# A change to a kernel

A Trainium2 kernel in Tile. Each change is traced through the code before it is run; then its result is given, and at the end why.

## The inputs

From the reference program:

~~~python
D_MODEL = 1024
BATCH = 1
SEQ = 2048
DEPTH = 1
DEC_BATCH = 8
DEC_SEQ = 8
PAST_LEN = 8192
PAGE_SIZE = 128
HEAD_DIM = 64
N_ATT_HEADS = 8
N_KV_HEADS = 4
Q_PER_KV = N_ATT_HEADS // N_KV_HEADS
D_ATT = N_ATT_HEADS * HEAD_DIM
D_KV = N_KV_HEADS * HEAD_DIM
ROT_DIM = HEAD_DIM // 4
ROPE_THETA = 500000.0
DILATED_GROUPS = ((128, 1), (512, 4), (2048, 16))
MAX_WINDOW = max(w for w, _ in DILATED_GROUPS)
ATT_BLOCK = 128
ATT_SCALE = HEAD_DIM ** -0.5
NEG_BIG = -1e30
SSM_HEAD_DIM = 64
N_SSM_HEADS = 8
D_SSM = N_SSM_HEADS * SSM_HEAD_DIM
SSM_GROUPS = 2
HEADS_PER_SSM_GROUP = N_SSM_HEADS // SSM_GROUPS
D_STATE = 128
CONV_WIDTH = 4
SSD_CHUNK = 128
D_XBC = D_SSM + 2 * SSM_GROUPS * D_STATE
D_MIX = D_ATT + D_SSM
IN_SPLITS = (D_ATT, D_ATT + D_KV, D_ATT + 2 * D_KV, D_ATT + 2 * D_KV + D_SSM,
             D_ATT + 2 * D_KV + D_SSM + D_XBC)
D_IN_PROJ = D_ATT + 2 * D_KV + D_SSM + D_XBC + N_SSM_HEADS
D_FF = 4 * D_MODEL
RMS_EPS = 1e-5
~~~

The reference program's inputs, by name, type and shape:

~~~text
x_prompt: float32 [1, 2048, 1024]
x_sample: float32 [8, 8, 1024]
cache_k: float32 [1, 8, 2048, 4, 64]
cache_v: float32 [1, 8, 2048, 4, 64]
state_conv: float32 [1, 8, 3, 1024]
state_ssm: float32 [1, 8, 8, 64, 128]
w_in: float32 [1, 1024, 2568]
w_out: float32 [1, 1024, 1024]
conv_w: float32 [1, 4, 1024]
conv_b: float32 [1, 1024]
dt_bias: float32 [1, 8]
a_log: float32 [1, 8]
d_skip: float32 [1, 8]
ssm_norm: float32 [1, 512]
norm_mix: float32 [1, 1024]
norm_mlp: float32 [1, 1024]
w_up: float32 [1, 1024, 4096]
w_down: float32 [1, 4096, 1024]
norm_final: float32 [1024]
~~~

## The kernel

This version passes the check below. Parts that the changes do not touch are left out, as marked.

~~~python
from contextlib import ExitStack
import numpy as np
import concourse.bass as bass
import concourse.bass_isa as bass_isa
import concourse.tile as tile
from concourse import mybir
F32 = mybir.dt.float32
F32R = mybir.dt.float32r
AF = mybir.ActivationFunctionType
ALU = mybir.AluOpType
AX = mybir.AxisListType
PSUM = bass.MemoryType.PSUM
DRAM = bass.MemoryType.DRAM
P = 128
D = 1024
KT = D // P
S = 2048
NB = 8
BS = 256
DB, DT = 8, 8
DS = 32
NH, NKV, HD = 8, 4, 64
NV = NKV * HD + 8
SB = 512
NSB = S // SB
NEG = -1e30
EPS = 1e-5
FF = 4096
NC = S // P
NEWP = 1280
GR = 4
XQ = 6
NBX = BS + DS
GW = 4
XG = 3
STEP = (None, 0, 2, 4, 5, 7, 8, 10, 12, 13, 15, 15, 15, 15, 15, 15)
LATE = 6
NBC = 2
# ... lines 39 to 47 stand in the diff
WORK = ('', 'sb', 'ba', 'b')
LEAD = 4
COPY = 4
def plan(*legs):
    out, slot, done = [0] * 64, 0, 0
    for slots, n in legs:
        for i in range(slots):
            out[slot + i] = done + (i + 1) * n // slots
        slot, done = slot + slots, done + n
    return out[:slot] + [done] * (64 - slot)
PLAN = (plan((10, 10), (46, 48)), plan((38, 48), (18, 26)), plan((56, 48)))
OG = 3
AQ = ('xn', 'ac', 'o3', 'z', 'xz')
FUP = 2
TAIL = 4
YS = 3
MERGE = True
SQB = 1
HSB = 2
AMB = 4
WRB = 4
# ... lines 69 to 76 left out
class K:
    pass
# ... lines 79 to 87 left out
def build(nc, tc, ctx, I, O, dbg=None, stop=None):
    dbg = dbg or {}
    k = K()
    k.steps = []
    dq = lambda g: nc.scalar if g in AQ else nc.sync
    cp = ctx.enter_context(tc.tile_pool(name="const", bufs=1))
    dr = ctx.enter_context(tc.tile_pool(name="scr", bufs=1, space=DRAM))
# ... lines 95 to 101 left out
    g_mix = cp.tile([P, KT], F32, name="g_mix")
# ... lines 103 to 105 left out
    k_s = [dr.tile([NKV, HD, 2, 2, SB], F32, name=f"k_s{s}") for s in range(2)]
    qs_s = dr.tile([NH, HD, DB * DT], F32, name="qs_s")
    ks_s = dr.tile([NKV, HD, DB * DT], F32, name="ks_s")
    v3_s = dr.tile([S, 3, NKV, P], F32, name="v3_s")
    v_s, dv1_s, dv2_s = (v3_s[:, j] for j in range(3))
    xz_s = dr.tile([12, P, S], F32, name="xz_s")
    xzs_s = dr.tile([12, P, DB * DT], F32, name="xzs_s")
    o12_s = dr.tile([NKV, P, NSB, 2 * SB], F32, name="o12_s")
    o3_s = dr.tile([NKV, P, NSB * 2, 16, 32], F32, name="o3_s")
    den_s = [dr.tile([NKV, NSB, 2 * SB], F32, name=f"den_s{j}") for j in range(3)]
    p1x = ExitStack()
    wp = p1x.enter_context(tc.tile_pool(name="w", bufs=1, reuse_waits="tile", side="right"))
# ... lines 118 to 130 left out
    pn = K()
# ... lines 132 to 136 left out
    def load_w(src, pool=None, rp=None, after=None):
        if rp is None:
            raw = yp.tile([P, 4 * NBX], F32, tag="xq", name="raw", bufs=XQ)[:, :D].rearrange("p (k m) -> p k m", k=KT)
        else:
            raw = gp.tile([P, KT, P], F32, tag=rp, name="raw")
        nc.sync.dma_start(raw, src)
        pl, nb = (pool, 2) if pool else (wp, GW)
        hi = pl.tile([P, KT, P], F32R, tag="wh", name="wh", bufs=nb)
        lo = pl.tile([P, KT, P], F32R, tag="wl", name="wl", bufs=nb)
        behind(split(nc, hi, lo, raw), after)
        return hi, lo
    def mm3(ps, wh, wl, xh, xl, n, m=None):
        for kk in range(KT):
# ... lines 150 to 153 left out
            k.zl = nc.tensor.matmul(ps, wl(kk), xh(kk), start=False, stop=kk == KT - 1)
        return f
    def rstd(pool, ss, n, scale, extra=None, ps=None, o=0):
# ... lines 157 to 168 left out
        for (t0, t1, w) in [(0, 2, P)] + [(t, t + 1, w) for t, w in cut[2:]]:
            k.rc = nc.vector.tensor_scalar(rc[:w, t0:t1], ps[:w, z + t0:z + t1], scale, EPS, op0=ALU.mult, op1=ALU.add)
            nc.gpsimd.tensor_tensor(rc[:w, t0:t1], rc[:w, t0:t1], half_neg[:w].to_broadcast([w, t1 - t0]), op=ALU.pow)
# ... lines 172 to 176 left out
    g1x = ExitStack()
    gp = g1x.enter_context(tc.tile_pool(name="g1", bufs=1, reuse_waits="tile"))
    pa = g1x.enter_context(tc.tile_pool(name="pa", bufs=3, space=PSUM, reuse_waits="tile"))
    px1 = g1x.enter_context(tc.tile_pool(name="px1", bufs=1, space=PSUM, reuse_waits="tile"))
# ... lines 181 to 201 left out
    def prep_x(i):
# ... lines 203 to 206 left out
        for q in range(4):
            sq = gp.tile([P, 2 * NBX], F32, tag="sq", name="sq", bufs=SQ1).rearrange("p (a n) -> p a n", a=2)[:, :, :n]
            nc.scalar.activation(sq, xr[q], AF.Square)
            if q == 0:
                eng.tensor_tensor(ss, sq[:, 0], sq[:, 1], op=ALU.add)
            else:
                for kk in range(2):
                    eng.tensor_tensor(ss, ss, sq[:, kk], op=ALU.add)
        rs = rstd(gp, ss, n, 1.0 / D, None, px1.tile([P, 512], F32, tag="r", name="ps_r", bufs=2))
        xn_t[i] = []
        for q in range(4):
            xq = gp.tile([P, 2, 2, NBX], F32R, tag="xq", name="xq", bufs=8)[:, :, :, :n]
            for kk in range(2):
                nc.vector.scalar_tensor_tensor(xr[q][:, kk], xr[q][:, kk], g_mix[:, 2 * q + kk:2 * q + kk + 1], rs,
                                               op0=ALU.mult, op1=ALU.mult)
            k.px = split(nc, xq[:, 0], xq[:, 1], xr[q])
            dq('xn').dma_start(xn_s[i][q], xq.bitcast(F32))
            xn_t[i].append(xq)
    rawz = [gp.tile([P, 4 * NBX], F32, tag="xq", name="rawz", bufs=8)[:, :D].rearrange("p (k m) -> p k m", k=KT)
            for _ in range(4)]
    wz = [[gp.tile([P, KT, P], F32R, tag=f"z{j}", name=f"wz{j}", bufs=4) for j in range(2)] for _ in range(4)]
# ... lines 228 to 235 left out
    for m in range(2, 6):
        wq.append(load_w(I["wqk"][m], gp if m >= 4 else None, f"st{m}", k.px))
    wvh, wvl = [], []
    rawv = [gp.tile([P, 4, NBX], F32, tag="xr", name="rawv", bufs=3)[:, :, :NV] for _ in range(2)]
# ... lines 240 to 249 left out
    for i in range(NB):
# ... lines 251 to 254 left out
        if half == 0:
            for m in range(6):
                stage[m] = gp.tile([P, 2, SB], F32R, tag=f"st{m}", name=f"st{m}")
# ... lines 258 to 262 left out
        def qk_part():
            for m in range(6):
# ... lines 265 to 285 left out
                if m < 4:
                    if m == 0:
                        nc.vector.tensor_tensor(t1, t1, sw, op=ALU.add)
# ... lines 289 to 293 left out
                    if i < 2:
                        qsm = gp.tile([P, DS], F32, tag="qsm", name="qsm", bufs=2)
                        nc.scalar.activation(qsm, src[:, BS:], AF.Copy, scale=0.125)
                        if m == 0:
                            for h2 in range(2):
                                dq('qs').dma_start(qs_s[:, 8 * h2:8 * h2 + 8, ssl], qsm[64 * h2:64 * h2 + 64])
                        else:
                            dq('qs').dma_start(qs_s[:, 16 * m:16 * m + 16, ssl], qsm)
                    if half == 1:
                        sg = stage[m].bitcast(F32)
                        if m == 0:
                            for h2 in range(2):
                                dq('q').dma_start(q_s[s // 2][:, 8 * h2:8 * h2 + 8, s % 2], sg[64 * h2:64 * h2 + 64])
                        else:
                            for h in range(NH):
                                dq('q').dma_start(q_s[s // 2][h, 16 * m:16 * m + 16, s % 2], sg[16 * h:16 * h + 16])
                else:
                    kf = gp.tile([P, NBX], F32, tag="kf", name="kf", bufs=2)[:, :n]
                    j = m - 4
                    if m == 4:
                        for r0 in (0, 64):
                            nc.vector.tensor_tensor(kf[r0:r0 + 32], t1[r0:r0 + 32], sw[r0:r0 + 32], op=ALU.add)
# ... lines 316 to 321 left out
                    dq('kT').dma_start(O["kT"][j, :, i * BS:(i + 1) * BS], kf[:, :BS])
                    if i < 2:
                        ks = kf[:, BS:]
                        if m == 4:
                            for h2 in range(2):
                                dq('qs').dma_start(ks_s[:, 8 * h2:8 * h2 + 8, ssl], ks[64 * h2:64 * h2 + 32])
                                dq('qs').dma_start(ks_s[2 * h2:2 * h2 + 2, 16:32, ssl], ks[64 * h2 + 32:64 * h2 + 64])
                        else:
                            dq('qs').dma_start(ks_s[:, 32:64, ssl], ks)
                    if half == 1:
                        sg = stage[m].bitcast(F32)
                        if m == 4:
                            for h2 in range(2):
                                for g in range(NKV):
                                    r0 = 64 * h2 + 8 * g
                                    dq('k').dma_start(k_s[s // 2][g, 8 * h2:8 * h2 + 8, s % 2], sg[r0:r0 + 8])
                                for e in range(2):
                                    r0 = 64 * h2 + 32 + 16 * e
                                    dq('k').dma_start(k_s[s // 2][2 * h2 + e, 16:32, s % 2], sg[r0:r0 + 16])
                        else:
                            for g in range(NKV):
                                dq('k').dma_start(k_s[s // 2][g, 32:64, s % 2], sg[32 * g:32 * g + 32])
        def v_part():
# ... lines 345 to 347 left out
            for (o, p0, mrows, c) in tiles:
# ... lines 349 to 351 left out
                for kk in range(KT):
# ... lines 353 to 355 left out
                    nc.tensor.matmul(ps, xl, wvh[kk // 2][:, kk % 2], start=False, stop=kk == KT - 1)
# ... lines 357 to 359 left out
                if c == NC:
                    dq('vs').dma_start(O["vnew"][pv], vf[:, :NV - 8])
                    continue
                rows = slice(c * P, (c + 1) * P)
                v4 = vf[:, :NV - 8].rearrange("p (g d) -> p g d", g=NKV)
                dq('vO').dma_start(O["v"][rows], vf[:, :NV - 8])
                v_t[c] = v4
                vhl = gp.tile([P, 3, NKV, 2, HD], F32R, tag="vhl", name="vhl", bufs=2)
                nj = 1 + (c >= 1) + (c >= 4)
                for j, back in enumerate((0, 1, 4)[:nj]):
                    src = v4
                    if back:
                        src = gp.tile([P, NKV, HD], F32, tag="dv", name="dv", bufs=2)
                        nc.gpsimd.tensor_tensor(src, v_t[c - back], v4, op=ALU.subtract)
                    split(nc, vhl[:, j, :, 0], vhl[:, j, :, 1], src)
                dq('v3').dma_start(v3_s[rows, :nj].rearrange("t j g d -> t j (g d)"),
                                  vhl[:, :nj].rearrange("p j g h d -> p j (g h d)").bitcast(F32))
        def z_part(i):
            n, xn = nblk(i), xn_t.pop(i)
            for m in range(4):
# ... lines 380 to 385 left out
                dq('z').dma_start(xz_s[8 + m, :, i * BS:(i + 1) * BS], ev[:, :BS])
                if i < 2:
                    dq('z').dma_start(xzs_s[8 + m, :, i * DS:(i + 1) * DS], ev[:, BS:])
# ... lines 389 to 396 left out
    room = [[gp.tile([P, 4, NBX], F32, tag="xr", name="small", bufs=3).rearrange("p k n -> p (k n)"), 0] for _ in range(2)]
# ... lines 398 to 403 left out
    ac_s = dr.tile([NC, 8, P], F32, name="ac_s")
    acs_s = dr.tile([8, 64], F32, name="acs_s")
    dtb = gp.tile([P, 8], F32, name="dtb")
    behind(nc.sync.dma_start(dtb, I["dtb"].to_broadcast([P, 8])), k.gate)
    Aneg = gp.tile([P, 8], F32, name="Aneg")
    behind(nc.sync.dma_start(Aneg, I["alog"].to_broadcast([P, 8])), k.gate)
# ... lines 410 to 424 left out
    nc.vector.tensor_tensor(x_, dt_all, dtb[:, None, :].to_broadcast([P, NC + 1, 8]), op=ALU.add)
# ... lines 426 to 429 left out
    nc.vector.tensor_scalar(w_, e_, 2.0, None, op0=ALU.add)
    nc.vector.reciprocal(w_, w_)
# ... lines 432 to 436 left out
    for n in (15, 13, 11, 9, 7, 5, 3):
        nc.vector.scalar_tensor_tensor(fl(q_), fl(q_), 1.0 / n, fl(t_), op0=ALU.add, op1=ALU.mult)
    nc.vector.scalar_tensor_tensor(fl(q_), fl(q_), 1.0, fl(w_), op0=ALU.add, op1=ALU.mult)
    nc.vector.tensor_scalar(x_, x_, 0.0, None, op0=ALU.max)
    nc.vector.scalar_tensor_tensor(fl(dtv), fl(q_), 2.0, fl(x_), op0=ALU.mult, op1=ALU.add)
    dA = small([P, NC + 1, 8])
    nc.vector.tensor_tensor(dA, dtv, Aneg[:, None, :].to_broadcast([P, NC + 1, 8]), op=ALU.mult)
# ... lines 444 to 460 left out
    nc.vector.tensor_tensor(dAm, dA[:64, NC][:, None, :].to_broadcast([64, DB, 8]),
                            bmask[:, :, None].to_broadcast([64, DB, 8]), op=ALU.mult)
# ... lines 463 to 474 left out
    dq('ac').dma_start(ac_s.rearrange("c h t -> (c h) t"), acT)
# ... lines 476 to 479 left out
    dq('ac').dma_start(acs_s, acTs)
    g1x.close()
    yp = p1x.enter_context(tc.tile_pool(name="g2", bufs=1, reuse_waits="tile", side="right"))
    pg = p1x.enter_context(tc.tile_pool(name="pg", bufs=2, space=PSUM, reuse_waits="tile", side="right"))
    if stop == "g1":
        p1x.close()
# ... lines 486 to 489 left out
    hp = ctx.enter_context(tc.tile_pool(name="hst", bufs=1))
    atx = ExitStack()
    at = atx.enter_context(tc.tile_pool(name="at", bufs=1, reuse_waits="tile"))
    atqx = ExitStack()
    atq = atqx.enter_context(tc.tile_pool(name="atq", bufs=1, reuse_waits="tile"))
    pb = atx.enter_context(tc.tile_pool(name="pb", bufs=2, space=PSUM, reuse_waits="tile"))
    m1 = at.tile([P, SB], mybir.dt.uint8, name="m1")
    m2 = at.tile([P, SB], mybir.dt.uint8, name="m2")
    m3 = at.tile([P, 2 * NSB, 1, 32], F32, name="m3")
# ... lines 499 to 506 left out
    nc.vector.tensor_copy(rows_r[:, 0:96], zeros[:, 0:96])
    nc.vector.tensor_copy(rows_r[:, 96:128], ones_r.bitcast(F32)[:, 0:32])
    nc.vector.tensor_copy(rows_r[:, 128:224], zeros[:, 0:96])
    def bank1(ps):
        return ps.rearrange("p (h z b) -> p h z b", h=2, z=16)
    def bank2(ps):
        return ps.rearrange("p (h m r b) -> p h m r b", h=2, m=4, r=2)
    def bank3(ps):
        return ps.rearrange("p (a z b) -> p a z b", a=8, z=2)
    def flat(a):
        return a.rearrange("p h z b -> p (h z b)")
    def half3(a, zh):
        return a.rearrange("p (h z b) -> p h (z b)", h=2, z=16)[:, :, 256 * zh:256 * zh + 256]
    def chunk1(a, c):
        return a[:, :, :, 8 * c:8 * c + 8]
    def chunk2(a, r):
        return a.rearrange("p h (m r) b -> p h m r b", r=4)[:, :, :, r]
    def pair2(a, half):
        return a.rearrange("p h (m r) b -> p (h m) (r b)", r=4)[:, :, 64 * half:64 * half + 64]
    class G:
        pass
# ... lines 528 to 533 stand in the diff
            G_.qt, G_.kA, G_.kB = qt, kA, kB
        for sj in parts:
            ss = slice(2 * sj, 2 * sj + 2)
            for hl in range(2):
                sl = slice(64 * hl, 64 * hl + 64)
                for h_, kt in enumerate((kA, kB)):
                    nc.sync.dma_start(kt[sl, 2 * sj * SB:2 * (sj + 1) * SB].rearrange("p (s c) -> p s c", s=2).bitcast(F32),
                                      k_s[sj][g, :, :, h_])
                for j in range(2):
                    nc.sync.dma_start(qt[sl, ss, j].rearrange("p s z b -> p s (z b)").bitcast(F32), q_s[sj][2 * g + j, :, :, hl])
        return G_
    def qk(G_, ps, items):
        first = True
        for (ksl, mv, ov) in items:
            for kt in (G_.kA, G_.kB):
                k.mm = nc.tensor.matmul(ov, kt[:, ksl], mv, start=first, stop=False, skip_group_check=True)
                first = False
    def att_qk3(G_):
        G_.S3 = [at.tile([P, NSB, 2, 8, 32], F32, tag="S3", name="S3", bufs=4) for _ in range(2)]
        G_.S3v = [t.rearrange("p s h z b -> p (s h) z b") for t in G_.S3]
        q3 = G_.qt.rearrange("p s h z b -> p (s h) z b")
        for z0 in range(0, 16, 2):
            ps = pb.tile([P, 512], F32, tag="qk", name="ps_qk3", bufs=3)
            qk(G_, ps, [(slice(z0 + e, S, 16), q3[:, :, z0 + e], bank3(ps)[:, :, e]) for e in range(2)])
            nc.vector.tensor_tensor(G_.S3v[z0 // 8][:, :, z0 % 8:z0 % 8 + 2], bank3(ps),
                                    m3.to_broadcast([P, 2 * NSB, 2, 32]), op=ALU.add)
    def att_a(G_, g, s):
        T = G()
        T.g, T.s = g, s
        rows = slice(s * SB, (s + 1) * SB)
        qv = G_.qt[:, s]
        T.A = []
# ... lines 566 to 606 left out
        T.V1 = at.tile([P, 4, P], F32R, tag="V1", name="V1", bufs=VB)
        T.V2 = at.tile([P, 4, P], F32R, tag="V2", name="V2", bufs=VB)
        T.dV1 = at.tile([P, 4, P], F32R, tag="dV1", name="dV1", bufs=VB)
        T.dV2 = at.tile([P, 4, P], F32R, tag="dV2", name="dV2", bufs=VB)
# ... lines 611 to 622 left out
        T.M = at.tile([P, 2 * SB], F32, tag="w4", name="M", bufs=W4)
        nc.vector.tensor_tensor(T.M, flat(T.A[0]), flat(T.A[1]), op=ALU.max)
# ... lines 625 to 637 left out
    def att_b(G_, T):
        g, s = T.g, T.s
        psd = pb.tile([P, 512], F32, tag="den", name="ps_den", bufs=1)
        for n, A in enumerate(T.A):
# ... lines 642 to 649 left out
        for grp, A in enumerate(T.A):
            V, dV = (T.V1, T.dV1) if grp == 0 else (T.V2, T.dV2)
            for half in range(2):
# ... lines 653 to 688 left out
                else:
                    ov = pair2(O12, half)
                    nc.vector.tensor_tensor(ov, ov, ps.rearrange("p (a b) -> p a b", a=8), op=ALU.add)
        dq('o12L' if g == 3 and s == 3 else 'o12').dma_start(o12_s[g, :, s], flat(O12))
        den = den_out(psd)
        q = dq('denL' if g == 3 and s == 3 else 'den')
        q.dma_start(den_s[0][g, s].rearrange("(x f b) -> f x b", f=2, b=16), den[0:64:32].rearrange("f (x b) -> f x b", b=16))
        q.dma_start(den_s[1][g, s].rearrange("(x f b) -> f x b", f=2, b=64), den[64:128:32].rearrange("f (x b) -> f x b", b=64))
    def att_c(G_, g):
        for z0 in range(0, 16, 4):
# ... lines 699 to 717 left out
            dq('o3L' if g == 3 else 'o3').dma_start(o3_s[g, :, :, z0:z0 + 4], O3)
            if z0 % 8 == 4:
                den = den_out(psd)
                nc.sync.dma_start(den_s[2][g].rearrange("s (h c f b) -> c f (s h) b", h=2, c=2, f=4)[z0 // 8],
# ... lines 722 to 731 left out
    def g2(grp, ws, i, xn, step):
        n = nblk(i)
        for m in range(grp, grp + GR):
# ... lines 735 to 738 left out
            if m == grp and step is not None:
                behind(f, k.steps[step])
            ev = yp.tile([P, NBX], F32, tag="ev", name="ev", bufs=2)[:, :n]
            nc.scalar.activation(ev, ps, AF.Copy)
            dq('xz').dma_start(xz_s[m, :, i * BS:(i + 1) * BS], ev[:, :BS])
            if i < 2:
                dq('xz').dma_start(xzs_s[m, :, i * DS:(i + 1) * DS], ev[:, BS:])
            yield
    def cload(nm, shape):
        t = cp.tile(shape, F32, name=nm)
        behind(nc.sync.dma_start(t, I[nm]), k.gate)
        return t
    convw = cload("convw", [P, 8, 4])
    convb = cload("convb", [P, 8])
    dskip = cload("dskip", [P, 4])
    normw = cload("normw", [P, 4])
    g_mlp = cload("g_mlp", [P, KT])
    g_fin = cload("g_fin", [P, KT])
    for t in (convw, convb, normw):
        nc.vector.tensor_scalar(t, t, 0.5, None, op0=ALU.mult)
    G_ = att_load(0, None, (0,))
    ws0 = [load_w(I["wxz"][m]) for m in range(GR)]
    xq0 = load_xn(0)
    att_load(0, G_, (1,))
    T = att_a(G_, 0, 0)
    for step in range(NKV * NSB):
        g, s = divmod(step, NSB)
        Gn, Tn = G_, None
        if step + 1 < NKV * NSB:
            g1, s1 = divmod(step + 1, NSB)
# ... lines 769 to 774 stand in the diff
        G_, T = Gn, Tn
    for i in range(NB):
        for _ in g2(0, ws0, i, load_xn(i) if i else xq0, STEP[i]):
            pass
    ws4 = [load_w(I["wxz"][m]) for m in range(4, 8)]
    def xbc(lo, hi):
        for i in range(lo, hi):
# ... lines 782 to 790 stand in the diff
        for nm, t in (("o12_s", o12_s), ("o3_s", o3_s), ("xzs_s", xzs_s)):
            if nm in dbg:
                nc.sync.dma_start(dbg[nm], t)
        return
    c2 = ctx.enter_context(tc.tile_pool(name="c2", bufs=1, reuse_waits="tile"))
    pm = ctx.enter_context(tc.tile_pool(name="pm", bufs=3, space=PSUM, reuse_waits="tile"))
    pd = ctx.enter_context(tc.tile_pool(name="pd", bufs=2, space=PSUM, reuse_waits="tile"))
    k.rot = 0
    def psm(name):
        return pm.tile([P, 512], F32, tag="m", name=name)
    def psd(name):
        return pd.tile([P, 512], F32, tag="pd", name=name)
    smx = [c2.tile([P, KT, DB * DT], F32R, name=f"smx{j}") for j in range(2)]
    r_s = dr.tile([NKV, NSB, 2 * SB], F32, name="r_s")
    h_s = [dr.tile([KT, P, 2, NB2], F32, name=f"h_s{T}") for T in range(4)]
    sp = ctx.enter_context(tc.tile_pool(name="ssd", bufs=1, reuse_waits="tile"))
    w0 = ctx.enter_context(tc.tile_pool(name="w0", bufs=1, reuse_waits="tile"))
    k.wi = 0
    def load_wm(src):
        def ring(tag, name, n, dt):
            pl, nb = (w0, W0) if k.wi % n < W0 else (mp, n - W0)
            return pl.tile([P, 4, P], dt, tag=tag, name=name, bufs=nb)
        raw = ring("raw", "raw_m", WRB, F32)
        k.wd = nc.sync.dma_start(raw, src)
        hi = ring("wh", "wm_h", WHB, F32R)
        lo = ring("wl", "wm_l", WHB, F32R)
        k.at["ACT"] = nc.scalar.activation(hi, raw, AF.Copy)
        nc.vector.tensor_tensor(lo, raw, hi.bitcast(F32), op=ALU.subtract)
        k.at["SP"] = k.wd
        k.wi += 1
        return hi, lo
    cx = ExitStack()
    tp = cx.enter_context(tc.tile_pool(name="dtp", bufs=1, reuse_waits="tile"))
    dens = [tp.tile([P, P], F32, name=f"dent{j}") for j in range(3)]
    for t, d in zip(dens, den_s):
        nc.sync.dma_start(t, d.rearrange("g s (a b) -> (g s a) b", b=P))
    dent = dens[0]
    for t in dens[1:]:
        nc.vector.tensor_tensor(dent, dent, t, op=ALU.add)
    nc.vector.reciprocal(dent, dent)
    dq('rs').dma_start(r_s.rearrange("g s (a b) -> (g s a) b", b=P), dent)
    st = K()
    st.h = None
# ... lines 834 to 865 stand in the diff
        for m in range(8):
            nc.scalar.activation(cv[:, m], xc[:, m, 3:], AF.Identity, scale=convw[:, m, 3:4], bias=convb[:, m:m + 1])
            for tap in range(3):
                nc.vector.scalar_tensor_tensor(cv[:, m], xc[:, m, tap:tap + P], convw[:, m, tap:tap + 1], cv[:, m],
                                               op0=ALU.mult, op1=ALU.add)
            if m % 2:
                next(L.late, None)
                yield
                for h in range(m - 1, m + 1):
                    nc.scalar.activation(ar[:, h], ar[:, h], AF.Exp, bias=nacum[:, c, h:h + 1])
        zt, ea = L.zt, L.ea
        nc.scalar.activation(ea, ea, AF.Exp)
        th = xc.rearrange("p m t -> p (m t)")[:, :8 * P]
        nc.scalar.activation(th, f1(cv), AF.Tanh)
        nc.vector.scalar_tensor_tensor(f1(cv), th, 1.0, f1(cv), op0=ALU.add, op1=ALU.mult)
        nc.scalar.activation(y, zt, AF.Tanh, scale=0.5)
        nc.vector.scalar_tensor_tensor(f1(zt), f1(y), 1.0, f1(zt), op0=ALU.add, op1=ALU.mult)
        yield
        px = psm("ps_xt")
        for m in range(4):
            nc.tensor.transpose(px[:, m * P:(m + 1) * P], cv[:, m], ident)
        x8 = px.rearrange("p (h d) -> p h d", h=8)
        xdt = tx.tile([P, 8, HD], F32, tag="xdt", name="xdt", bufs=nb)
        xw = tx.tile([P, 8, HD], F32, tag="xw", name="xw", bufs=nb)
        nc.vector.tensor_tensor(xdt, x8, dtv[:, c, :, None].to_broadcast([P, 8, HD]), op=ALU.mult)
        nc.vector.tensor_tensor(xw, x8, wend[:, c, :, None].to_broadcast([P, 8, HD]), op=ALU.mult)
# ... lines 892 to 896 left out
        bt = tx.tile([P, 2, P], F32, tag="bt", name="bt", bufs=nb)
        nc.scalar.activation(bt, pbt[:, :256].rearrange("p (g n) -> p g n", g=2), AF.Copy)
        yield
        cb = pbt[:, 256:].rearrange("p (g n) -> p g n", g=2)
        for g in range(2):
            nc.vector.tensor_tensor(ar[:, 4 * g:4 * g + 4], ar[:, 4 * g:4 * g + 4],
                                    cb[:, g:g + 1].to_broadcast([P, 4, P]), op=ALU.mult)
        py = psm("ps_y")
        for h in range(8):
            nc.tensor.matmul(py[64 * (h % 2):64 * (h % 2) + 64, (h // 2) * P:(h // 2) * P + P], xdt[:, h], ar[:, h],
                             start=True, stop=True, skip_group_check=True)
        py4 = py.rearrange("p (m t) -> p m t", m=4)
        if st.h is not None:
            po = psm("ps_yo")
            for m in range(4):
                nc.tensor.matmul(po[:, m * P:(m + 1) * P], st.h[:, m * P:(m + 1) * P], cv[:, 6 + m // 2],
                                 start=True, stop=True, skip_group_check=True)
            nc.vector.tensor_tensor(ea, po.rearrange("p (m t) -> p m t", m=4), ea, op=ALU.mult)
            nc.vector.tensor_tensor(y, py4, ea, op=ALU.add)
# ... lines 916 to 922 left out
        if st.h is not None:
            nc.gpsimd.tensor_tensor(hn.rearrange("p (h d) -> p h d", h=8), st.h.rearrange("p (h d) -> p h d", h=8),
                                    cdec[:, c, :, None].to_broadcast([P, 8, HD]), op=ALU.mult)
            nc.vector.tensor_tensor(hn, hn, pst, op=ALU.add)
        else:
            nc.scalar.activation(hn, pst, AF.Copy)
        st.h = hn
        yield
        for m in range(4):
            nc.vector.scalar_tensor_tensor(y[:, m], cv[:, m], dskip[:, m:m + 1], y[:, m], op0=ALU.mult, op1=ALU.add)
        nc.gpsimd.tensor_tensor(y, y, zt, op=ALU.mult)
        yield
        sq = tx.tile([P, 4, P], F32, tag="xw", name="sq2", bufs=nb)
        nc.scalar.activation(sq, y, AF.Square)
        nc.gpsimd.tensor_tensor(sq[:, 0::2], sq[:, 0::2], sq[:, 1::2], op=ALU.add)
        pr_ = psm("ps_ss")
        rc = tx.tile([P, 2], F32, tag="rc", name="rc_s", bufs=nb)
        dg = tx.tile([P, 2, P], F32, tag="rb", name="dg_s", bufs=nb)
        for g in range(2):
            nc.tensor.matmul(pr_[:, 508 + g:509 + g], sq[:, 2 * g], ones[:, 0:1], start=True, stop=True, skip_group_check=True)
        nc.vector.tensor_scalar(rc, pr_[:, 508:510], 1.0 / 1024, EPS, op0=ALU.mult, op1=ALU.add)
        nc.gpsimd.tensor_tensor(rc, rc, half_neg.to_broadcast([P, 2]), op=ALU.pow)
        for g in range(2):
            nc.scalar.activation(dg[:, g], ident, AF.Copy, scale=rc[:, g:g + 1])
        nc.tensor.matmul(pr_[:, :256], ones, f1(dg), start=True, stop=True, skip_group_check=True)
# ... lines 948 to 951 left out
        split(nc, mix[0][:, 4:, a, o:o + P], mix[1][:, 4:, a, o:o + P], y)
        yield
    def merge_load(s, i, nc, tx):
        pr, j = divmod(i, 2)
        parts = []
        rd = tx.tile([P, SB], F32, tag="rd", name="rd")
        def loads():
            for src in (o12_s, o3_s):
                for part in range(2):
                    t = tx.tile([P, SB], F32, tag="am", name="am", bufs=4)
# ... lines 962 to 968 left out
                    yield
            for e in range(2):
                nc.sync.dma_start(rd[64 * e:64 * e + 64],
                                  r_s[2 * pr + e:2 * pr + e + 1, s, j * SB:(j + 1) * SB].to_broadcast([64, SB]))
            yield
        return parts, rd, loads()
    def merge(i, L, mix, nc):
        v3 = lambda t: t.rearrange("p (z b) -> p z b", z=16)
        parts, rd, _ = L
        nc.gpsimd.tensor_tensor(parts[2], parts[2], parts[3], op=ALU.add)
        nc.vector.tensor_tensor(parts[0], parts[0], parts[1], op=ALU.add)
        yield
        an = parts[1]
        nc.vector.tensor_tensor(parts[0], parts[0], parts[2], op=ALU.add)
        nc.vector.tensor_tensor(an.rearrange("p (b z) -> p z b", z=16), v3(parts[0]), v3(rd), op=ALU.mult)
        split(nc, mix[0][:, i, :, :BS], mix[1][:, i, :, :BS], an.rearrange("p (a n) -> p a n", a=2))
        yield
    def mixsmp(T, mix):
        for a in range(2):
            s0 = 2 * sum(SM[:T]) + a * SM[T]
# ... lines 989 to 1000 stand in the diff
            c = 4 * T + j
            M = merge_load(T, j, nc, tx)
            for p, _ in enumerate(ssd(c, L, mix, nc, tx, te, nb)):
                if p == 6 and j < 3:
                    L = ssd_load(c + 1, nc, te, nb)
                elif p > 0:
                    next(M[2], None)
                yield
            for _ in M[2]:
                pass
            yield from merge(j, M, mix, nc)
        own.close()
    def work(T, mix):
        for part in WORK[T]:
            if part == "b":
                yield from branch(T, mix, pn)
            elif part == "s":
                yield from sample_ssm(nc, tc, I, O, psm, ident, ones, E)
            else:
                yield from sample_att(nc, tc, I, O, psm, ident, qs_s, ks_s, smx, kn_s)
        if SM[T]:
            mixsmp(T, mix)
    def mm(ps, wh, wl, xh, xl, nk=4, first=True, last=True, after=None):
        for kk in range(nk):
            behind(nc.tensor.matmul(ps, wh[:, kk], xh(kk), start=first and kk == 0, stop=False), after)
            after = None
            nc.tensor.matmul(ps, wh[:, kk], xl(kk), start=False, stop=False)
            r = nc.tensor.matmul(ps, wl[:, kk], xh(kk), start=False, stop=last and kk == nk - 1)
        return r
    mix = mixtiles()
# ... lines 1031 to 1037 stand in the diff
        pass
    for m in range(8):
        dq('cp').dma_start(O["convp"][:, m], xz_s[m, :, S - 3:])
    wout0 = [load_wm(I["wout"][0, :, 4 * h:4 * h + 4]) for h in range(2)] if W0 else None
    cx.close()
    p1x.close()
    if stop == "smp":
        return
    mp = ctx.enter_context(tc.tile_pool(name="mlp", bufs=1, reuse_waits="tile"))
    pa = ctx.enter_context(tc.tile_pool(name="pm3", bufs=3, space=PSUM, reuse_waits="tile"))
    class Q:
        pass
    class Cols:
        def __init__(c, n, a=None):
            c.n, c.a, c.w = n, a, 2 * BS if a is None else n
        def __call__(c, t):
            return t[:, :, :c.n] if c.a is None else t[:, c.a, :c.n]
        def bank(c, ps):
            return ps.rearrange("p (a n) -> p a n", a=2) if c.a is None else ps[:, :c.n]
    def pair(tag, name, bufs, dt=F32):
        return mp.tile([P, 2, NB2], dt, tag=tag, name=name, bufs=bufs)
    def out(T, mix):
        n = BS + SM[T]
        X = Q()
        X.T, X.n = T, n
        X.cols = [Cols(n, a) for a in range(2)] if SM[T] or not MERGE else [Cols(n)]
        X.xh = [pair("xh", "xh_m", 8, F32R) for _ in range(KT)]
        X.xl = [pair("xl", "xl_m", 8, F32R) for _ in range(KT)]
        ss = pair("ss", "ss_m", 1)
        for m in range(KT):
# ... lines 1068 to 1072 left out
            for c in X.cols:
                ps = c.bank(pa.tile([P, 512], F32, tag="pa", name="ps_o"))
                for h in range(2):
                    mm(ps, w[h][0], w[h][1], lambda kk: c(mix[0][:, 4 * h + kk]), lambda kk: c(mix[1][:, 4 * h + kk]),
                       first=h == 0, last=h == 1, after=k.zl if T == m == h == 0 else None)
                h_ = c(t)
                nc.vector.tensor_tensor(h_, h_, ps, op=ALU.add)
# ... lines 1080 to 1084 left out
            dq('h').dma_start(h_s[T][m, :, :, :n], t[:, :, :n])
        X.rs = pair("rs", "rs", 1)
        for c in X.cols:
            nc.scalar.activation(c(X.rs), norm(c, ss), AF.Copy)
# ... lines 1089 to 1095 left out
    def sumsq(c, ss, h, m, eng=None):
# ... lines 1097 to 1101 left out
        (eng or nc.gpsimd).tensor_tensor(c(ss), c(ss), c(sq), op=ALU.add)
    def load_acc(X, T):
        X.acc = []
        for m in range(KT):
# ... lines 1106 to 1108 left out
    def up(X, f):
# ... lines 1110 to 1113 left out
        for c in X.cols:
# ... lines 1115 to 1119 left out
            nc.vector.scalar_tensor_tensor(r, ps, 0.0, c(X.rs), op0=ALU.max, op1=ALU.mult)
# ... lines 1121 to 1124 left out
    def down_w(X, w, us, m, c):
# ... lines 1126 to 1130 left out
        k.at["DVE"] = nc.vector.tensor_tensor(h, h, ps, op=ALU.add)
        return h
    def down(X, ch, us, tick):
        for m in range(KT):
# ... lines 1135 to 1142 left out
    def scale(X, m, c, rs):
        y = c(X.acc[m])
        return nc.vector.scalar_tensor_tensor(y, y, g_fin[:, m:m + 1], rs, op0=ALU.mult, op1=ALU.mult)
    def final(X, T):
        n = X.n
        for c in X.cols:
            rs = norm(c, X.sf)
            for m in range(KT):
                scale(X, m, c, rs)
                if c is X.cols[-1]:
                    dq('y').dma_start(O["yT"][T, m, :, :, :n], X.acc[m][:, :, :n])
    def finish(X, us):
# ... lines 1155 to 1158 left out
        def tail(a):
            c = X.cols[a]
            rs = norm(c, X.sf, sq)
            def one(m):
                d = scale(X, m, c, rs)
# ... lines 1164 to 1166 left out
            todo.extend((one, m) for m in range(KT))
        def step(m, a):
            c = X.cols[a]
            h = down_w(X, ws[m], us, m, c)
            if m == KT - 1:
# ... lines 1172 to 1175 left out
        for m in range(KT - TAIL):
            ws[m] = load_wm(I["wdn"][7, m])
            for a in range(2):
                step(m, a)
        for m in range(KT - TAIL, KT):
            ws[m] = load_wm(I["wdn"][7, m])
            step(m, 0)
        for m in range(KT - TAIL, KT):
            step(m, 1)
            if m == KT - TAIL:
# ... lines 1186 to 1195 left out
    X = out(0, mix)
    us = [up(X, f) for f in range(4)]
    k.slot = 0
    for T in range(4):
        load_acc(X, T)
        gen = None
        if T < 3:
            nmix = mixtiles()
# ... lines 1204 to 1214 left out
        for ch in range(8):
# ... lines 1216 to 1218 left out
            elif T < 3:
                for _ in gen:
# ... lines 1221 to 1223 left out
            if T == 3 and ch == 7:
                for _ in range(8):
# ... lines 1226 to 1232 left out
        if T < 3:
# ... lines 1234 to 1236 left out
            X = Xn
    nc.sync.dma_start(O["ssmp"], st.h)
def sample_ssm(nc, tc, I, O, psm, ident, ones, E):
# ... lines 1240 to 1242 left out
    NT = DB * DT
    ld = E["ld"]
    with ExitStack() as cx:
        sp = cx.enter_context(tc.tile_pool(name="smp1", bufs=1, reuse_waits="tile"))
        mix = sp.tile([P, 4, NT], F32, name="mix")
        xc = sp.tile([P, 8, DB, DT + 3], F32, name="xc_s")
        cv = sp.tile([P, 8, DB, DT], F32, name="cv_s")
        c3 = [sp.tile([P, 8, DB, 3], F32, name=f"c3{j}") for j in range(2)]
# ... lines 1251 to 1253 left out
        nc.vector.tensor_copy(m3_(xc)[:, :, 3:], m3_(cv))
        nc.vector.tensor_copy(m3_(xc)[:, :, 0:3], m3_(c3[0]))
        nc.vector.tensor_copy(m3_(c3[1]), m3_(cv)[:, :, DT - 3:])
        nc.sync.dma_start(O["convs"], c3[1])
        for m in range(8):
            nc.vector.tensor_scalar(cv[:, m], xc[:, m, :, 3:], convw[:, m, 3:4], convb[:, m:m + 1], op0=ALU.mult, op1=ALU.add)
            for tap in range(3):
                nc.vector.scalar_tensor_tensor(cv[:, m], xc[:, m, :, tap:tap + DT], convw[:, m, tap:tap + 1], cv[:, m],
                                               op0=ALU.mult, op1=ALU.add)
        th = sp.tile([P, 8, DB, DT], F32, name="th_s")
        nc.scalar.activation(th, cv, AF.Tanh)
        f2 = lambda t: t.rearrange("p m b t -> p (m b t)")
        nc.vector.scalar_tensor_tensor(f2(cv), f2(th), 1.0, f2(cv), op0=ALU.add, op1=ALU.mult)
        cf = cv.rearrange("p m b t -> p m (b t)")
        zt = sp.tile([P, 4, NT], F32, name="zt_s")
        ld(nc.sync.dma_start(zt, xzs_s[8:12].rearrange("m p t -> p m t")))
        tz = f2(th)[:, :4 * NT]
        f3 = lambda t: t.rearrange("p m t -> p (m t)")
        nc.scalar.activation(tz, f3(zt), AF.Tanh, scale=0.5)
        nc.vector.scalar_tensor_tensor(f3(zt), tz, 1.0, f3(zt), op0=ALU.add, op1=ALU.mult)
# ... lines 1274 to 1276 left out
        xdt = sp.tile([NT, 8, HD], F32, name="xdt_s")
        xw = sp.tile([NT, 8, HD], F32, tag="xw_s", name="xw_s")
        x8 = px[:NT].rearrange("p (h d) -> p h d", h=8)
        nc.vector.tensor_tensor(xdt, x8, dtv[:NT, NC, :, None].to_broadcast([NT, 8, HD]), op=ALU.mult)
        nc.vector.tensor_tensor(xw, x8, wend[:NT, NC, :, None].to_broadcast([NT, 8, HD]), op=ALU.mult)
# ... lines 1282 to 1286 left out
        bt = sp.tile([NT, 2, P], F32, name="bt_s")
        nc.scalar.activation(bt, pbt[:NT, :256].rearrange("p (g n) -> p g n", g=2), AF.Copy)
        ar = sp.tile([NT, 8, NT], F32, name="ar_s")
        ld(nc.sync.dma_start(ar, acs_s[None].to_broadcast([NT, 8, NT])))
        sm = sp.tile([NT, NT], F32, name="smk")
        ld(nc.sync.dma_start(sm, I["smk"]))
        nc.vector.tensor_tensor(ar, ar, sm[:, None, :].to_broadcast([NT, 8, NT]), op=ALU.add)
        for h in range(8):
            nc.scalar.activation(ar[:, h], ar[:, h], AF.Exp, bias=nacum[:NT, NC, h:h + 1])
        for g in range(2):
            nc.vector.tensor_tensor(ar[:, 4 * g:4 * g + 4], ar[:, 4 * g:4 * g + 4],
                                    pbt[:NT, None, 256 + g * NT:256 + (g + 1) * NT].to_broadcast([NT, 4, NT]), op=ALU.mult)
        cm = sp.tile([P, 2, DB * (NT + DT)], F32, name="cm")
# ... lines 1300 to 1302 left out
        yield
        po = psm("ps_yos")
        for b in range(DB):
            h0 = sp.tile([P, 512], F32, tag="h0", name="h0", bufs=3)
# ... lines 1307 to 1310 left out
            bm = sp.tile([NT, 2, P], F32, tag="bm", name="bm", bufs=2)
# ... lines 1312 to 1316 left out
            hn = sp.tile([P, 512], F32, tag="h0", name="hn_s", bufs=3)
            nc.gpsimd.tensor_tensor(hn.rearrange("p (h d) -> p h d", h=8), h0.rearrange("p (h d) -> p h d", h=8),
                                    decs[:, b, :, None].to_broadcast([P, 8, HD]), op=ALU.mult)
            nc.vector.tensor_tensor(hn, hn, pst, op=ALU.add)
            nc.sync.dma_start(O["ssms"][:, b], hn)
            yield
        yo = sp.tile([NT, 8, HD], F32, tag="xw_s", name="yo")
        nc.vector.tensor_tensor(yo, po[:NT].rearrange("p (h d) -> p h d", h=8), ea_s[:, :, None].to_broadcast([NT, 8, HD]), op=ALU.mult)
        yo_f = yo.rearrange("p h d -> p (h d)")
        py = psm("ps_ys")
# ... lines 1327 to 1329 left out
        for h in range(8):
            nc.tensor.matmul(py[64 * (h % 2):64 * (h % 2) + 64, (h // 2) * NT:(h // 2) * NT + NT], xdt[:, h], ar[:, h],
                             start=False, stop=False, skip_group_check=True)
        y = sp.tile([P, 4, NT], F32, name="y_s")
        for m in range(4):
            nc.vector.scalar_tensor_tensor(y[:, m], cf[:, m], dskip[:, m:m + 1], py[:, m * NT:(m + 1) * NT], op0=ALU.mult, op1=ALU.add)
        nc.vector.tensor_tensor(y, y, zt, op=ALU.mult)
        sq = sp.tile([P, 4, NT], F32, name="sq_s")
        nc.scalar.activation(sq, y, AF.Square)
        nc.vector.tensor_tensor(sq[:, 0::2], sq[:, 0::2], sq[:, 1::2], op=ALU.add)
        pr_ = psm("ps_sss")
        rc = sp.tile([NT, 2], F32, name="rc_p")
        dg = sp.tile([NT, 2, NT], F32, name="dg_p")
        for g in range(2):
            nc.tensor.matmul(pr_[:NT, 508 + g:509 + g], sq[:, 2 * g], ones[:, 0:1], start=True, stop=True, skip_group_check=True)
        nc.vector.tensor_scalar(rc, pr_[:NT, 508:510], 1.0 / 1024, EPS, op0=ALU.mult, op1=ALU.add)
        nc.gpsimd.tensor_tensor(rc, rc, half_neg[:NT].to_broadcast([NT, 2]), op=ALU.pow)
# ... lines 1347 to 1350 left out
        for m in range(4):
            nc.vector.scalar_tensor_tensor(mix[:, m], y[:, m], normw[:, m:m + 1], rb[:, m // 2], op0=ALU.mult, op1=ALU.mult)
        split(nc, smx[0][:, 4:], smx[1][:, 4:], mix)
        yield
def sample_att(nc, tc, I, O, psm, ident, qs_s, ks_s, smx, kn_s):
    NT = DB * DT
    with ExitStack() as cx:
        sp = cx.enter_context(tc.tile_pool(name="smp", bufs=1, reuse_waits="tile"))
        mix = sp.tile([P, 4, NT], F32, name="mixA")
        qz = sp.tile([P, 2, DB, 2, 2, DT], F32, name="qz")
        nc.vector.memset(qz, 0.0)
        kn = sp.tile([P, 2, NT], F32, name="kn")
        qr = sp.tile([P, 256], F32, tag="ao", name="qr", bufs=1).rearrange("p (a j n) -> p a j n", a=2, j=2)
# ... lines 1364 to 1370 left out
        sk = sp.tile([P, NEWP + DT], F32, name="sk")
        nc.sync.dma_start(sk, I["sk"])
        pk = psm("ps_kn")
        kr = sp.tile([P, 256], F32, tag="ao", name="kr", bufs=1).rearrange("p (a d) -> p a d", a=2)[:NT]
# ... lines 1375 to 1380 left out
        yield
        mixa = mix.rearrange("p (a j) n -> p a j n", a=2)
        for bp in range(DB // 2):
            Sx = sp.tile([P, NEWP + DT], F32, tag="Sx", name="Sx", bufs=1)
            V = []
            for be in range(2):
                b = 2 * bp + be
                vn = sp.tile([DT, 256], F32, tag="vn", name="vn", bufs=2)
# ... lines 1389 to 1391 left out
                for n0 in range(0, NEWP + DT, 512):
# ... lines 1393 to 1395 left out
                    for pr in range(2):
                        kt = sp.tile([P, 512], F32, tag="kts", name="kts", bufs=3)
# ... lines 1398 to 1404 left out
                    nc.vector.tensor_tensor(Sx[r0:r0 + 64, n0:n1], ps[r0:r0 + 64, :n1 - n0], sk[r0:r0 + 64, n0:n1], op=ALU.add)
                yield
            mx = sp.tile([P, 1], F32, tag="mx", name="mx", bufs=1)
            nc.vector.tensor_reduce(mx, Sx, axis=AX.X, op=ALU.max, negate=True)
            nc.scalar.activation(Sx, Sx, AF.Exp, bias=mx)
            dn = sp.tile([P, 1], F32, tag="dn", name="dn", bufs=2)
            nc.vector.tensor_reduce(dn, Sx, axis=AX.X, op=ALU.add)
            nc.vector.reciprocal(dn, dn)
            NK = NEWP // P
            PT = []
            for q0 in range(0, NK + 1, 4):
                q1 = min(q0 + 4, NK + 1)
                ps = psm("ps_pt")
                pt_ = sp.tile([P, q1 - q0, P], F32, tag="PT", name="PT", bufs=3)
# ... lines 1419 to 1426 left out
            yield
            po = psm("ps_po")
            for be in range(2):
                o = po[64 * be:64 * be + 64, :256]
                for j in range(5):
                    v = sp.tile([P, 2, 256], F32, tag="vts", name="vts", bufs=2)
# ... lines 1433 to 1437 left out
                yield
            ao = sp.tile([P, 256], F32, tag="ao", name="ao", bufs=1)
# ... lines 1440 to 1448 left out
            yield
        split(nc, smx[0][:, :4], smx[1][:, :4], mix)
# ... lines 1451 to 1462 left out
def masks():
# ... lines 1464 to 1472 left out
    m3 = np.repeat(m3, 2, axis=1).reshape(P, 2 * NSB, 1, 32).astype(np.float32)
# ... lines 1474 to 1493 left out
def mtiles(w, cols):
    w = w[:, cols]
    return np.ascontiguousarray(w.reshape(KT, P, -1, P).transpose(2, 1, 0, 3))
# ... lines 1497 to 1504 left out
def prep(x):
    x = {n: np.asarray(a) for n, a in x.items()}
    A = {}
    xpT = x["x_prompt"][0].T.reshape(KT, P, S)
    xsT = x["x_sample"].reshape(DB * DT, D).T.reshape(KT, P, DB * DT)
    xb = np.zeros((KT, P, NB, NBX), np.float32)
    xb[:, :, :, :BS] = xpT.reshape(KT, P, NB, BS)
    xb[:, :, :2, BS:] = xsT.reshape(KT, P, 2, DS)
# ... lines 1513 to 1541 left out
    xr = np.zeros((KT, P, 8, NB2), np.float32)
    xr[:, :, :, :BS] = xpT.reshape(KT, P, 8, BS)
    for T in range(4):
# ... lines 1545 to 1547 left out
    A["xres"] = xr.reshape(KT, P, 4, 2, NB2).transpose(2, 0, 1, 3, 4)
# ... lines 1549 to 1551 left out
    A["wdn"] = x["w_down"][0].reshape(8, 4, P, KT, P).transpose(0, 3, 2, 1, 4)
    A["tabq"] = rope_tables()
    return {n: np.ascontiguousarray(a) for n, a in A.items()}
OUTS = {
    "kT": (2, P, S), "v": (S, 256), "vnew": (DB * DT, 256), "yT": (4, KT, P, 2, NB2), "convp": (P, 8, 3),
    "ssmp": (P, 512), "ks": (DB, 2048, 256), "vs": (DB, 2048, 256), "convs": (P, 8, DB, 3), "ssms": (P, DB, 512),
}
def post(r):
    f = lambda a: np.ascontiguousarray(a, dtype=np.float32)
    yT = r["yT"].transpose(0, 3, 4, 1, 2).reshape(8, NB2, D)
# ... lines 1562 to 1566 left out
    sp = r["ssmp"].T.reshape(1, 1, 8, 64, P)
    cs = r["convs"].transpose(2, 3, 1, 0).reshape(1, DB, 3, 1024)
    ss = r["ssms"].transpose(1, 2, 0).reshape(1, DB, 8, 64, P)
    return (f(yp.reshape(1, S, D)), f(ys.reshape(DB, DT, D)), f(k.reshape(1, 1, S, 4, 64)),
            f(r["v"].reshape(1, 1, S, 4, 64)), f(cp), f(sp), f(r["ks"].reshape(1, DB, 2048, 4, 64)),
            f(r["vs"].reshape(1, DB, 2048, 4, 64)), f(cs), f(ss))
def kernel(**inputs):
# ... lines 1574 to 1579 left out
    with tile.TileContext(nc, schedule_with_timeline_sim=True) as tc:
        with ExitStack() as ctx:
# ... lines 1582 to 1584 left out
~~~

## The check

Each version is built for the chip and then run in the instruction-level simulator with its race detector on. The run must end, and the outputs must be finite and agree with the reference within bounds. A version can fail by a data race, a semaphore race, a deadlock, NaN or inf, wrong values, a read of memory that it has not written, or a refusal by the build. The simulator fills memory that was never written with NaN and refuses most reads of bytes that still belong to an earlier tile. Tile gives a tile its slot at its first write; tiles of one tag take their slots in the order in which the code first writes them, while other ready work may be reordered; a deadlock over slots is found when the kernel is built.

## Change 1, to the kernel above

~~~diff
--- before.py
+++ after.py
@@ -39,9 +39,8 @@
 HB = 4
 SBF = 5
 VB = 1
-NBY = 2
 NBZ = 2
-NBE = 2
+NBE = 1
 W4 = 4
 SM = (0, 0, 0, 32)
 NB2 = BS + max(SM)
@@ -528,6 +527,30 @@
     qt = atq.tile([P, NSB, 2, 16, 32], F32R, name="qt")
     kA = atq.tile([P, S], F32R, name="kA")
     kB = atq.tile([P, S], F32R, name="kB")
+    def ssd_load(c, nc, te, nb):
+        L = K()
+        y = te.tile([P, 4, P], F32, tag="y", name="y", bufs=1)
+        xc = te.tile([P, 8, P + 3], F32, tag="xc", name="xc", bufs=nb)
+        lo_t = 0 if c else 3
+        if c == 0:
+            nc.vector.memset(xc[:, :, 0:3], 0.0)
+        nc.sync.dma_start(xc[:, :, lo_t:], xz_s[0:8].rearrange("m p t -> p m t")[:, :, c * P - 3 + lo_t:(c + 1) * P])
+        ar = te.tile([P, 8, P], F32, tag="ar", name="ar", bufs=nb)
+        nc.sync.dma_start(ar, ac_s[c:c + 1].to_broadcast([P, 8, P]))
+        L.xc, L.ar, L.y = xc, ar, y
+        def late():
+            L.zt = te.tile([P, 4, P], F32, tag="zt", name="zt", bufs=NBZ if nb > 1 else 1)
+            nc.sync.dma_start(L.zt, xz_s[8:12].rearrange("m p t -> p m t")[:, :, c * P:(c + 1) * P])
+            L.ea = te.tile([P, 4, P], F32, tag="ea", name="ea", bufs=NBE if nb > 1 else 1)
+            yield
+            for e in range(2):
+                nc.sync.dma_start(L.ea[64 * e:64 * e + 64], ac_s[c:c + 1, e::2].to_broadcast([64, 4, P]))
+            yield
+        L.late = late()
+        if nb > 1:
+            for _ in L.late:
+                pass
+        return L
     def att_load(g, G_=None, parts=(0, 1)):
         if G_ is None:
             G_ = G()
@@ -769,6 +792,10 @@
             if s1 == 0:
                 Gn = att_load(g1)
             Tn = att_a(Gn, g1, s1)
+            if step + 2 == NKV * NSB:
+                atqx.close()
+                te0 = p1x.enter_context(tc.tile_pool(name="te0", bufs=1, reuse_waits="tile", side="right"))
+                L0 = ssd_load(0, nc, te0, NBC)
         att_b(G_, T)
         if s == NSB - 1:
             att_c(G_, g)
@@ -782,9 +809,7 @@
             yield from g2(4, ws4, i, load_xn(i), STEP[8 + i])
     for _ in xbc(0, 8 - LATE):
         pass
-    atqx.close()
     atx.close()
-    te0 = p1x.enter_context(tc.tile_pool(name="te0", bufs=1, reuse_waits="tile", side="right"))
     tx0 = p1x.enter_context(tc.tile_pool(name="tx0", bufs=1, reuse_waits="tile", side="right"))
     if stop == "at":
         p1x.close()
@@ -834,32 +859,9 @@
     def mixtiles():
         return [sp.tile([P, KT, 2, NB2], F32R, tag=f"mix{j}", name=f"mix{j}") for j in range(2)]
     f1 = lambda t: t.rearrange("p m t -> p (m t)")
-    def ssd_load(c, nc, te, nb):
-        L = K()
-        xc = te.tile([P, 8, P + 3], F32, tag="xc", name="xc", bufs=nb)
-        lo_t = 0 if c else 3
-        if c == 0:
-            nc.vector.memset(xc[:, :, 0:3], 0.0)
-        nc.sync.dma_start(xc[:, :, lo_t:], xz_s[0:8].rearrange("m p t -> p m t")[:, :, c * P - 3 + lo_t:(c + 1) * P])
-        ar = te.tile([P, 8, P], F32, tag="ar", name="ar", bufs=nb)
-        nc.sync.dma_start(ar, ac_s[c:c + 1].to_broadcast([P, 8, P]))
-        L.xc, L.ar = xc, ar
-        def late():
-            L.zt = te.tile([P, 4, P], F32, tag="zt", name="zt", bufs=NBZ if nb > 1 else 1)
-            nc.sync.dma_start(L.zt, xz_s[8:12].rearrange("m p t -> p m t")[:, :, c * P:(c + 1) * P])
-            L.ea = te.tile([P, 4, P], F32, tag="ea", name="ea", bufs=NBE if nb > 1 else 1)
-            yield
-            for e in range(2):
-                nc.sync.dma_start(L.ea[64 * e:64 * e + 64], ac_s[c:c + 1, e::2].to_broadcast([64, 4, P]))
-            yield
-        L.late = late()
-        if nb > 1:
-            for _ in L.late:
-                pass
-        return L
     def ssd(c, L, mix, nc, tx, te, nb):
         xc, ar = L.xc, L.ar
-        y = te.tile([P, 4, P], F32, tag="y", name="y", bufs=NBY if nb > 1 else 1)
+        y = L.y
         cv = te.tile([P, 8, P], F32, tag="cv", name="cv", bufs=nb)
         nc.gpsimd.affine_select(ar, ar, pattern=[[0, 8], [1, P]], compare_op=ALU.is_ge, fill=NEG, base=0,
                                 channel_multiplier=-1)
@@ -989,12 +991,12 @@
             sl = slice(s0, s0 + SM[T])
             for j in range(2):
                 nc.scalar.activation(mix[j][:, :, a, BS:BS + SM[T]], smx[j][:, :, sl], AF.Copy)
-    def branch(T, mix, nc, nb=1, tx=None, te=None):
+    def branch(T, mix, nc, nb=1, tx=None, te=None, L=None):
         own = ExitStack()
         if tx is None:
             tx = own.enter_context(tc.tile_pool(name="tx", bufs=1, reuse_waits="tile"))
         te = te or tx
-        L = ssd_load(4 * T, nc, te, nb)
+        L = L or ssd_load(4 * T, nc, te, nb)
         for _ in range(LEAD):
             yield
         for j in range(4):
@@ -1031,7 +1033,7 @@
     E = dict(dtv=dtv, ea_s=ea_s, nacum=nacum, wend=wend, decs=decs, bmask=bmask, convw=convw, convb=convb, dskip=dskip,
              normw=normw, half_neg=half_neg, dr=dr, xzs_s=xzs_s, acs_s=acs_s, qs_s=qs_s, ks_s=ks_s, smx=smx, ld=lambda d: behind(d, k.og))
     fill = xbc(8 - LATE, 8)
-    for i, _ in enumerate(branch(0, mix, nc, NBC, tx0, te0)):
+    for i, _ in enumerate(branch(0, mix, nc, NBC, tx0, te0, L0)):
         if i % 2 or i < 4:
             next(fill, None)
     for _ in fill:
~~~

### Trace

1. The hunks, in order.
- Constants: `NBY` goes, `NBE` 2→1. This touches tags `y` and `ea` of `te0`.
- `ssd_load` moves up beside `att_load`. It now creates `y` with `bufs=1` and returns it as `L.y`.
- Step loop: when `step + 2 == NKV * NSB`, `atqx` closes, `te0` opens on the right side, and `L0 = ssd_load(0, nc, te0, NBC)` is traced.
- The old `atqx.close()` and `te0` lines after `xbc(0, 8 - LATE)` go. `atx.close()` and `tx0` stay.
- `ssd` takes `y = L.y`.
- `branch` gains `L=None` and uses `L or ssd_load(4 * T, ...)`.
- The first `branch` call passes `L0`.

2. `NBE = 1`. Is there a slot cycle on `ea`? `ea` of chunk c is last read at `nc.vector.tensor_tensor(y, py4, ea, op=ALU.add)` or in omitted lines just after it. Chunk c+1's `ea` is first written by the DMA that `ssd_load(c + 1)` traces at `p == 6`. Counting yields in `ssd`: four inside the m loop (p = 0..3), one after the silu (p = 4), one after `bt` (p = 5), and one after `st.h = hn` (p = 6). The load of c+1 is therefore traced after the printed `ea` readers of c. The single slot frees without needing anything from c+1.

3. `y` with one buffer. At `p == 6` chunk c's `y` is still live, because `dskip`, `zt`, `Square` and the split follow. The new `te.tile(... tag="y" ...)` only names a tile. The slot is given at first write, which is `nc.scalar.activation(y, zt, AF.Tanh, scale=0.5)` inside `ssd(c+1)`. That comes after all of `ssd(c)` has been traced, `split(... y)` included. No cycle arises, and overlap is merely reduced. With nb = 1 the count was already 1.

4. Closing `atq` early. At step 14, `Tn = att_a(Gn, 3, 3)` has been traced, and it holds the last printed use of `G_.qt` (`qv = G_.qt[:, s]`). After the close come `att_b` for steps 14 and 15 and `att_c(G_, 3)`. The printed part of `att_b` reads `T.A`, V and dV. The heart of `att_c` and the call site of `att_qk3` are left out, so a later use of `qt` cannot be seen. `S3` itself lives in `at`, which stays open.

5. Pool order. The left side holds `at`, then `atq`, so `atq` closes on top. The right side holds `w`, `g2`, then `te0`, with `tx0` later on top. Both are properly nested, and `p1x` later closes all of the right-side pools.

6. Space, since `te0` now stands beside `at`.
- `y`: 2048 bytes.
- `xc`: 8·131·4 = 4192, twice = 8384.
- `ar`: 4096, twice = 8192.
- `zt`: 2048, twice = 4096.
- `ea`: 2048.
- `cv`: 4096, twice = 8192.
- Sum: 32960 bytes.

`atq` gives back `qt` 4·2·16·32·4 = 16384, plus `kA` 8192 and `kB` 8192, which is 32768. The new layout is larger by 192 bytes per partition. The total of `at` cannot be formed from the printed lines. The old counts would have given 37056, so the two cuts serve this fit. A refusal needs a slack under 192 bytes. That stays a small open risk.

7. The moved DRAM reads. `ssd_load(0)` issues four kinds of load:
- `ac_s[0:1]`, twice (`ar` and `ea`). It is written by `dq('ac').dma_start(ac_s...)` before `g1x.close()`, so it is in place.
- `xz_s[8:12]`, columns 0..127. It is written by `z_part`, with `xz_s[8 + m, :, i * BS:...]`. The definition stands in the first phase; its call sites are left out, but they have to use `xn_t` of that phase.
- `xz_s[0:8]`, columns 0..127, into `xc[:, :, 3:]`. Who writes these rows? The only printed writer is `g2`: `dq('xz').dma_start(xz_s[m, :, i * BS:(i + 1) * BS], ev[:, :BS])`, with m in `range(grp, grp + GR)`.

8. When is `g2` traced? By hand:
- Steps 0 to 13 of the attention loop run `att_a`, `att_b`, `att_c` and `att_load`. No printed line there advances a `g2` generator.
- Step 14 traces `L0`, which reads `xz_s[0:8, :, 0:128]`.
- Step 15 runs `att_b` and `att_c`.
- Only then does `for i in range(NB): for _ in g2(0, ws0, i, ...)` write rows 0..3, block 0 (columns 0..255) first.
- `ws4` is loaded after that, and `xbc(0, 8 - LATE)` = `xbc(0, 2)` writes rows 4..7 for blocks 0 and 1.

Every writer of these bytes is traced after the read.

9. Could the schedule still put the `g2` work first, given that `STEP[0]` is None and `g2` is meant to overlap attention? Dependencies come from access history in trace order. The read comes first, so the later writes to the same bytes become write-after-read and wait for the load. Tile may reorder independent work but not this pair. `behind(f, k.steps[step])` only adds a lower bound to `g2` matmuls and never orders the load after them. The former position, inside `branch(0, ...)` after `xbc(0, 2)`, had both row groups for block 0 traced ahead.

10. Does the new order deadlock? The first `g2` store waits on the `xc` load. That load waits on the space of `atq`, hence on the QK matmuls of step 15. Printed attention work needs no `ev` slot of `yp`, so the chain ends. `g2` is delayed rather than blocked.

11. The effect. `xz_s` is a scratch DRAM tile whose rows 0..7 hold nothing when L0 reads them, so the fill is NaN. `xc` feeds the conv activation, then `cv`, `xdt`, `st.h`, `ssmp` and `mix`. The fault is one step earlier: the DMA reads bytes that were never written. Later chunks (`ssd_load(1)` and on) are traced inside `branch` and read written rows.

12. `L or ssd_load(...)`: `K()` has no printed `__len__` or `__bool__`, so `L0` counts as true and the premature load is the one used. For T > 0 `L` is None and the load is fresh.

13. Weighing. The read of `xz_s[0:8, :, 0:128]` ahead of its only printed writers is certain on every schedule. The 192-byte growth and any unseen use of `qt` after the close are merely possible. NaN in the outputs would be the consequence of that read. The forecast is a failure by a read of never-written memory at the `xc` load of chunk 0.

Verdict before the run: it reads memory that it has not written, or goes out of bounds (chance of passing: 4 in 100).

### Result

The version produced NaN or inf.

~~~text
NonfiniteError: xz_s_83 has 131072 nan elements, 100%
~~~

## Trying a fix

Step 8 found this fault. The message's 131072 elements are 8 rows x 128 partitions x 128 columns, exactly chunk 0's `xc` source in `xz_s`. The repair must trace that one DMA after `xbc(0, 8 - LATE)` while leaving the other early loads in place.

~~~diff
--- before.py
+++ after.py
@@ -528,5 +528,5 @@
     kA = atq.tile([P, S], F32R, name="kA")
     kB = atq.tile([P, S], F32R, name="kB")
-    def ssd_load(c, nc, te, nb):
+    def ssd_load(c, nc, te, nb, now=True):
         L = K()
         y = te.tile([P, 4, P], F32, tag="y", name="y", bufs=1)
@@ -535,5 +535,7 @@
         if c == 0:
             nc.vector.memset(xc[:, :, 0:3], 0.0)
-        nc.sync.dma_start(xc[:, :, lo_t:], xz_s[0:8].rearrange("m p t -> p m t")[:, :, c * P - 3 + lo_t:(c + 1) * P])
+        L.fetch = lambda: nc.sync.dma_start(xc[:, :, lo_t:], xz_s[0:8].rearrange("m p t -> p m t")[:, :, c * P - 3 + lo_t:(c + 1) * P])
+        if now:
+            L.fetch()
         ar = te.tile([P, 8, P], F32, tag="ar", name="ar", bufs=nb)
         nc.sync.dma_start(ar, ac_s[c:c + 1].to_broadcast([P, 8, P]))
@@ -796,5 +798,5 @@
                 atqx.close()
                 te0 = p1x.enter_context(tc.tile_pool(name="te0", bufs=1, reuse_waits="tile", side="right"))
-                L0 = ssd_load(0, nc, te0, NBC)
+                L0 = ssd_load(0, nc, te0, NBC, False)
         att_b(G_, T)
         if s == NSB - 1:
@@ -810,4 +812,5 @@
     for _ in xbc(0, 8 - LATE):
         pass
+    L0.fetch()
     atx.close()
     tx0 = p1x.enter_context(tc.tile_pool(name="tx0", bufs=1, reuse_waits="tile", side="right"))
~~~

At the new place `g2` has been traced for rows 0..3 in all blocks and rows 4..7 in blocks 0 and 1, so the read depends on written columns 0..127. Tile counts and bytes stay the same, and the failing version evidently built. The `memset` still gives `xc` its slot before the DMA. What remains is a fault after the old stopping point, such as wrong values or a race in unseen lines; that risk looks small. Chance of passing: 88 in 100.

The patched version passed the check.

The patched version passed the check; it was not run on a chip. The patch cures the fault: the `xc` load now depends on the `g2` stores of block 0. It gives up only the early position of that one DMA; the early close of `atq`, the early `te0` and the loads of `ar`, `zt` and `ea` stay. The text before the patch says that the DMA must be traced after `xbc(0, 8 - LATE)`, which is stricter than needed: any place after the `g2` stores of both row groups for block 0 gives it written columns 0..127. That the early `zt` load reads written rows rests on the left-out call sites of `z_part`; the pass agrees with it.

## Why change 1 failed

The rule that decides the case comes from the settled way Tile derives dependencies: from the order in which the code is traced. A store traced after a read of the same bytes waits for that read and cannot feed it. Before the change the load stood inside `branch(0, ...)`, after both `g2` groups had been traced for block 0.

A chip would be harmed too: the first chunk's convolution would take whatever the scratch held, and so would the state passed on (not run).

The trace in hindsight. The trace reached the real cause. Step 8 decided it, with step 9 ruling out a rescue by the scheduler.

The NaN in the outputs that step 13 names was not what the run reported: the message names the scratch `xz_s_83` itself, so the NaN is reported at the input of that load. That does not refute the step.

Steps 4 and 7 rested on left-out lines. In step 9 the effect of `behind`, whose body is left out, was a guess, as was step 10's claim that the load waits on the space of `atq`.

The failing run got past the build, so the 192-byte growth fitted and no slot deadlock arose. The patched version still closes `atq` at step 14 of the attention loop and passes, so the use of `qt` after the close that step 4 could not exclude did no harm. The single buffers for `y` and `ea` passed with it, as steps 2 and 3 expected.

To carry over. When a prefetch from DRAM scratch is moved earlier in a Tile kernel, check for all the bytes it reads that every store whose value it needs is traced before the new position; a store traced later is ordered after the read, not before it.
